# Last adaLN gate projection moved into the second FFN as a three-way bf16 split, with its own pool and deferred schedule

A Trainium2 kernel in Tile, reviewed for correctness before it was run.

## The reference

~~~python
import math
import jax, jax.numpy as jnp
from jax import lax
import numpy as np
D_MODEL = 2048
BATCH = 1
SEQ = 256
DEPTH = 1
DEC_BATCH = 8
DEC_SEQ = 4
PAST_LEN = 2048
PAGE_SIZE = 128
MIX_WIDTH = D_MODEL
POOL_WIDTH = MIX_WIDTH // 2
RET_WIDTH = MIX_WIDTH - POOL_WIDTH
POOL_WINDOWS = (2, 4, 8, 16)
N_POOL_GROUPS = len(POOL_WINDOWS)
POOL_GROUP_DIM = POOL_WIDTH // N_POOL_GROUPS
POOL_BUF = max(POOL_WINDOWS) - 1
RET_HEADS = 4
RET_HEAD_DIM = RET_WIDTH // RET_HEADS
RET_CHUNK = 128
ROPE_BASE = 10000.0
D_FF = 5632
N_MOD = 9
EPS = 1e-6
IN_COLS = POOL_WIDTH + 4 * RET_WIDTH
kernel_name = "hymba_pool_retnet_macaron_adaln_step"
def rmsnorm(x, gain):
    x32 = x.astype(jnp.float32)
    y = x32 * lax.rsqrt(jnp.mean(x32 * x32, axis=-1, keepdims=True) + EPS)
    return (y * gain.astype(jnp.float32)).astype(x.dtype)
def modulate(h, shift, scale):
    return h * (1 + scale[:, None, :]) + shift[:, None, :]
def swiglu(h, w_gate, w_up, w_down):
    return (jax.nn.silu(h @ w_gate) * (h @ w_up)) @ w_down
def rotary(x, pos):
    half = x.shape[-1] // 2
    inv = ROPE_BASE ** (-jnp.arange(half, dtype=jnp.float32) / half)
    ang = pos[:, None] * inv[None, :]
    cos = jnp.cos(ang)[None, :, None, :]
    sin = jnp.sin(ang)[None, :, None, :]
    x1, x2 = x[..., :half], x[..., half:]
    return jnp.concatenate([x1 * cos - x2 * sin, x2 * cos + x1 * sin], axis=-1)
def pool_mixer(u, buf, pos0, pool_w, pool_scale):
    B, T, _ = u.shape
    u32 = u.astype(jnp.float32)
    ue = jnp.concatenate([buf.astype(jnp.float32), u32], axis=1)
    cs = jnp.cumsum(ue, axis=1)
    cs = jnp.concatenate([jnp.zeros_like(cs[:, :1]), cs], axis=1)
    end = POOL_BUF + 1
    pos = jnp.arange(T, dtype=jnp.float32) + pos0
    parts = []
    for g, w in enumerate(POOL_WINDOWS):
        sl = slice(g * POOL_GROUP_DIM, (g + 1) * POOL_GROUP_DIM)
        wsum = cs[:, end:end + T, sl] - cs[:, end - w:end - w + T, sl]
        count = jnp.minimum(pos + 1.0, float(w))
        parts.append(wsum / count[None, :, None] - u32[:, :, sl])
    m = jnp.stack(parts, axis=2)
    out = jnp.einsum('btgc,gcd->btgd', m, pool_w.astype(jnp.float32)).reshape(B, T, POOL_WIDTH)
    out = out * pool_scale.astype(jnp.float32)
    new_buf = ue[:, -POOL_BUF:]
    return out.astype(u.dtype), new_buf.astype(buf.dtype)
def retention(q, k, v, s0, pos0):
    B, T, _ = q.shape
    C = math.gcd(T, RET_CHUNK)
    n = T // C
    pos = jnp.arange(T, dtype=jnp.float32) + pos0
    def heads(t):
        return t.astype(jnp.float32).reshape(B, T, RET_HEADS, RET_HEAD_DIM)
    qh = rotary(heads(q), pos)
    kh = rotary(heads(k), pos) * (RET_HEAD_DIM ** -0.5)
    vh = heads(v)
    def chunks(t):
        return t.reshape(B, n, C, RET_HEADS, RET_HEAD_DIM).transpose(1, 0, 3, 2, 4)
    log_g = jnp.log(1.0 - jnp.power(2.0, -5.0 - jnp.arange(RET_HEADS, dtype=jnp.float32)))
    idx = jnp.arange(C, dtype=jnp.float32)
    diff = idx[:, None] - idx[None, :]
    intra = jnp.where(diff[None] >= 0, jnp.exp(jnp.maximum(diff, 0.0)[None] * log_g[:, None, None]), 0.0)
    q_dec = jnp.exp((idx + 1.0)[None, :] * log_g[:, None])
    k_dec = jnp.exp((C - 1.0 - idx)[None, :] * log_g[:, None])
    c_dec = jnp.exp(C * log_g)
    def step(S, xs):
        qc, kc, vc = xs
        scores = jnp.einsum('bhnd,bhmd->bhnm', qc, kc) * intra[None]
        o = jnp.einsum('bhnm,bhmv->bhnv', scores, vc)
        o = o + jnp.einsum('bhnd,bhdv->bhnv', qc, S) * q_dec[None, :, :, None]
        S = S * c_dec[None, :, None, None] + jnp.einsum('bhmd,bhmv->bhdv', kc * k_dec[None, :, :, None], vc)
        return S, o
    S, o = lax.scan(step, s0.astype(jnp.float32), (chunks(qh), chunks(kh), chunks(vh)))
    o = o.transpose(1, 0, 3, 2, 4).reshape(B, T, RET_HEADS, RET_HEAD_DIM)
    o = o * lax.rsqrt(jnp.mean(o * o, axis=-1, keepdims=True) + EPS)
    return o.reshape(B, T, RET_WIDTH), S.astype(s0.dtype)
def layer(x, c, pool_buf, ret_state, pos0, lw):
    (ada_w, ada_b, norm_ffn1, ffn1_w_gate, ffn1_w_up, ffn1_w_down, norm_mix, w_in, pool_w,
     pool_scale, w_out, norm_ffn2, ffn2_w_gate, ffn2_w_up, ffn2_w_down) = lw
    mods = jax.nn.silu(c) @ ada_w + ada_b
    sh1, sc1, gt1, sh2, sc2, gt2, sh3, sc3, gt3 = jnp.split(mods, N_MOD, axis=-1)
    h = modulate(rmsnorm(x, norm_ffn1), sh1, sc1)
    x = x + 0.5 * gt1[:, None, :] * swiglu(h, ffn1_w_gate, ffn1_w_up, ffn1_w_down)
    h = modulate(rmsnorm(x, norm_mix), sh2, sc2)
    proj = h @ w_in
    u, q, k, v, g = jnp.split(proj, [POOL_WIDTH, POOL_WIDTH + RET_WIDTH, POOL_WIDTH + 2 * RET_WIDTH,
                                     POOL_WIDTH + 3 * RET_WIDTH], axis=-1)
    pool_out, new_buf = pool_mixer(u, pool_buf, pos0, pool_w, pool_scale)
    ret_out, new_state = retention(q, k, v, ret_state, pos0)
    ret_out = (jax.nn.silu(g.astype(jnp.float32)) * ret_out).astype(x.dtype)
    mix = jnp.concatenate([pool_out, ret_out], axis=-1) @ w_out
    x = x + gt2[:, None, :] * mix
    h = modulate(rmsnorm(x, norm_ffn2), sh3, sc3)
    x = x + 0.5 * gt3[:, None, :] * swiglu(h, ffn2_w_gate, ffn2_w_up, ffn2_w_down)
    return x, new_buf, new_state
def trunk(x, c, pool_state, ret_state, pos0, weights, norm_final):
    new_pool, new_ret = [], []
    for l in range(DEPTH):
        lw = tuple(w[l] for w in weights)
        x, pb, rs = layer(x, c, pool_state[l], ret_state[l], pos0, lw)
        new_pool.append(pb)
        new_ret.append(rs)
    y = rmsnorm(x, norm_final)
    return y, jnp.stack(new_pool), jnp.stack(new_ret)
def setup_inputs(seed: int = 0) -> dict:
    key = jax.random.key(seed)
    ks = jax.random.split(key, 24)
    f = jnp.float32
    D, F = D_MODEL, D_FF
    def nrm(k, shape, scale):
        return jax.random.normal(k, shape, f) * scale
    def gain(k, shape):
        return 1.0 + 0.05 * jax.random.normal(k, shape, f)
    return {
        "x_prompt": nrm(ks[0], (BATCH, SEQ, D), 1.0),
        "x_sample": nrm(ks[1], (DEC_BATCH, DEC_SEQ, D), 1.0),
        "c_prompt": nrm(ks[2], (BATCH, D), 1.0),
        "c_sample": nrm(ks[3], (DEC_BATCH, D), 1.0),
        "state_pool": nrm(ks[4], (DEPTH, DEC_BATCH, POOL_BUF, POOL_WIDTH), 1.0),
        "state_ret": nrm(ks[5], (DEPTH, DEC_BATCH, RET_HEADS, RET_HEAD_DIM, RET_HEAD_DIM), 0.5),
        "ada_w": nrm(ks[6], (DEPTH, D, N_MOD * D), 0.3 * D ** -0.5),
        "ada_b": nrm(ks[7], (DEPTH, N_MOD * D), 0.01),
        "norm_ffn1": gain(ks[8], (DEPTH, D)),
        "ffn1_w_gate": nrm(ks[9], (DEPTH, D, F), D ** -0.5),
        "ffn1_w_up": nrm(ks[10], (DEPTH, D, F), D ** -0.5),
        "ffn1_w_down": nrm(ks[11], (DEPTH, F, D), F ** -0.5),
        "norm_mix": gain(ks[12], (DEPTH, D)),
        "w_in": nrm(ks[13], (DEPTH, D, IN_COLS), D ** -0.5),
        "pool_w": nrm(ks[14], (DEPTH, N_POOL_GROUPS, POOL_GROUP_DIM, POOL_GROUP_DIM), POOL_GROUP_DIM ** -0.5),
        "pool_scale": gain(ks[15], (DEPTH, POOL_WIDTH)),
        "w_out": nrm(ks[16], (DEPTH, MIX_WIDTH, D), MIX_WIDTH ** -0.5),
        "norm_ffn2": gain(ks[17], (DEPTH, D)),
        "ffn2_w_gate": nrm(ks[18], (DEPTH, D, F), D ** -0.5),
        "ffn2_w_up": nrm(ks[19], (DEPTH, D, F), D ** -0.5),
        "ffn2_w_down": nrm(ks[20], (DEPTH, F, D), F ** -0.5),
        "norm_final": gain(ks[21], (D,)),
    }
def reference(x_prompt, x_sample, c_prompt, c_sample, state_pool, state_ret,
              ada_w, ada_b, norm_ffn1, ffn1_w_gate, ffn1_w_up, ffn1_w_down,
              norm_mix, w_in, pool_w, pool_scale, w_out,
              norm_ffn2, ffn2_w_gate, ffn2_w_up, ffn2_w_down, norm_final):
    weights = (ada_w, ada_b, norm_ffn1, ffn1_w_gate, ffn1_w_up, ffn1_w_down, norm_mix, w_in,
               pool_w, pool_scale, w_out, norm_ffn2, ffn2_w_gate, ffn2_w_up, ffn2_w_down)
    bp = x_prompt.shape[0]
    pool0 = jnp.zeros((DEPTH, bp, POOL_BUF, POOL_WIDTH), state_pool.dtype)
    ret0 = jnp.zeros((DEPTH, bp, RET_HEADS, RET_HEAD_DIM, RET_HEAD_DIM), state_ret.dtype)
    y_prompt, pool_prompt, ret_prompt = trunk(x_prompt, c_prompt, pool0, ret0, 0, weights, norm_final)
    y_sample, pool_sample, ret_sample = trunk(x_sample, c_sample, state_pool, state_ret, PAST_LEN,
                                              weights, norm_final)
    return (y_prompt, y_sample, pool_prompt, ret_prompt, pool_sample, ret_sample)
_drawn_inputs = setup_inputs
def setup_inputs(seed=0):
    import zlib
    import numpy as np
    out = dict(_drawn_inputs(seed))
    spreads = {}
    factors = {'norm_ffn1': 8.0, 'pool_scale': 35.753, 'norm_ffn2': 8.0}
    for name, (base, spread) in spreads.items():
        noise = np.random.default_rng([zlib.crc32(name.encode()), seed]).standard_normal(out[name].shape)
        drawn = base * np.exp(spread * noise) if base else spread * noise
        out[name] = __import__('jax').numpy.asarray(drawn.astype(out[name].dtype))
    for name, factor in factors.items():
        out[name] = (out[name] * factor).astype(out[name].dtype)
    return out
~~~

## The kernel before

This version passed the check below.

Parts that the change does not touch are left out, as marked.

~~~python
import contextlib
import math
from contextlib import ExitStack
import concourse.bass as bass
import concourse.tile as tile
from concourse import mybir
from concourse._compat import with_exitstack
F32 = mybir.dt.float32
F32R = mybir.dt.float32r
BF16 = mybir.dt.bfloat16
AF = mybir.ActivationFunctionType
ALU = mybir.AluOpType
PSUM = bass.MemoryType.PSUM
P = 128
D = 2048
KT = D // P
SEQ = 256
DB, DS = 8, 4
TS = DB * DS
T = SEQ + TS
F = 5632
FT = F // P
NH, HD = 4, 256
CH = 128
NG = 4
WIN = (2, 4, 8, 16)
BUF = 15
GROUPS = ((0, 1), (1, 2), (2, 3), (3, 4), (4, 6), (6, 8), (8, 12), (12, 16))
PAST = 2048
EPS = 1e-6
NV = 9
C9 = 1 + DB
TB = T + C9 + 1
LOGG = [math.log(1.0 - 2.0 ** (-5 - h)) for h in range(NH)]
CDEC_P = [math.exp(CH * g) for g in LOGG]
CDEC_S = [math.exp(DS * g) for g in LOGG]
SLICES = (1, 2, 3, 4, 6)
SL0 = tuple(sum(SLICES[:i]) for i in range(len(SLICES)))
NSU = 32
ADA_RUN = 4
AHEAD = 1
FSUB = ((0, 16), (16, 32), (32, 44))
EXT_P = BUF + SEQ
EXT_S = BUF + DS
EXT = EXT_P + DB * EXT_S
def _slice_shape(nk):
    ks = 2 if nk % 2 else 1
    return ks, nk * 64 * ks, {1: 8, 2: 4, 3: 2, 4: 2, 6: 1, 8: 1}[nk]
@with_exitstack
def trunk_kernel(ctx: ExitStack, tc: tile.TileContext, a: dict, o: dict):
    nc = tc.nc
    const = ctx.enter_context(tc.tile_pool(name="const", bufs=1))
    act = ctx.enter_context(tc.tile_pool(name="act", bufs=1))
    rawp = ctx.enter_context(tc.tile_pool(name="rawp", bufs=3))
    wp = ctx.enter_context(tc.tile_pool(name="wp", bufs=4))
    blkp = ctx.enter_context(tc.tile_pool(name="blkp", bufs=12))
    sm = ctx.enter_context(tc.tile_pool(name="sm", bufs=1))
    mmp = ctx.enter_context(tc.tile_pool(name="mmp", bufs=4, space=PSUM))
    msp = ctx.enter_context(tc.tile_pool(name="msp", bufs=3, space=PSUM))
    adp = ctx.enter_context(tc.tile_pool(name="adp", bufs=1, space=PSUM))
    V, S, G, PE = nc.vector, nc.scalar, nc.gpsimd, nc.tensor
# ... lines 62 to 65 left out
    def cload(name, shape, eng=None):
        t = const.tile(list(shape), F32, tag=name, name=f"c_{name}")
        (eng or nc.sync).dma_start(out=t, in_=a[name])
        return t
    def blk(shape, dt=F32):
# ... lines 71 to 74 left out
        return blkp.tile(list(shape), dt, tag="blk", name=nm("blk"))
    def mm():
        return mmp.tile([P, 512], F32, tag="mm", name=nm("mm"))
    def ms():
        return msp.tile([P, 512], F32, tag="ms", name=nm("ms"))
    cT = blk([P, KT, C9])
    nc.sync.dma_start(out=cT, in_=a["cT"])
    csil = const.tile([P, KT, 32], F32, tag="csil", name="csil")
    G.memset(csil, 0.0)
    S.activation(out=csil[:, :, 0:C9], in_=cT, func=AF.Silu)
    x = act.tile([P, KT, T], F32, tag="x", name="x")
    hH = act.tile([P, KT, TB], F32R, tag="hH", name="hH")
    hL = act.tile([P, KT, TB], F32R, tag="hL", name="hL")
    mods = act.tile([P, NV, KT, C9], F32, tag="mods", name="mods")
    ident = cload("ident", [P, P], G)
    adab = cload("adab", [P, NV, KT], G)
    gains = cload("gains", [P, 4, KT], G)
    cosT = cload("cosT", [P, T], G)
    sinT = cload("sinT", [P, T], G)
    zero = const.tile([P, 512], BF16, tag="zero", name="zero")
    V.memset(zero, 0.0)
    mean = const.tile([P, 1], F32, tag="mean", name="mean")
    G.memset(mean, 1.0 / D)
    mhalf = const.tile([P, 4], F32, tag="mhalf", name="mhalf")
    G.memset(mhalf, -0.5)
    turned = []
    def ada_steps(ap, nunits, kpu, n, groups, done, ks=1, urgent=False):
        st = {"done": [0] * 4}
        ng = 4 // ks
        def load(i):
            raw = ada_pool[0].tile([P, 16 * P], F32, tag="araw", name=nm("araw"))
            nc.sync.dma_start(out=raw[:, :kpu * ng * n], in_=ap[i])
            return raw
        def unit(i, raw):
            r = raw[:, :kpu * ng * n].rearrange("p (k g n) -> p k g n", k=kpu, g=ng)
            if not any(st["done"]):
                st["ps"] = adp.tile([P, 512], F32, tag="ada", name=nm("aps"))
            ps = st["ps"]
            for k in range(kpu):
                kt = i * kpu + k
                for c in range(ng):
                    g = c * ks + kt % ks
                    st["done"][g] += 1
                    m = PE.matmul(ps[32 * g:32 * g + 32, :n], csil[:, kt, :], r[:, k, c, :],
                                  start=(st["done"][g] == 1), stop=(st["done"][g] == KT // ks),
                                  tile_position=(0, 32 * g))
            if min(st["done"]) == KT // ks:
                with tc.high_priority() if urgent else contextlib.nullcontext():
                    finish()
            return m
        def finish():
            q = n // P
            asb = sm.tile([P, 512], F32, tag="asb", name=nm("asb"))
            S.copy(out=asb[:, :n], in_=st["ps"][:, :n])
            tp = ms()
            for j in range(q):
                turned[:] = [PE.transpose(out=tp[:, j * P:(j + 1) * P], in_=asb[:, j * P:(j + 1) * P], identity=ident)]
            tvs = tp[:, :q * P].rearrange("p (q g k c) -> p k g q c", q=q, g=ng, k=ks)
            tv = tvs[:, 0]
            g = 0
            while g < ng:
                v, t0 = groups[g]
                e = g
                while e < ng and groups[e] == (v, t0 + (e - g) * q):
                    e += 1
                nr = e - g
                dst = mods[:, v, t0:t0 + nr * q, :].rearrange("p (g q) c -> p g q c", q=q)
                b = adab[:, v, t0:t0 + nr * q].rearrange("p (g q) -> p g q", q=q)
                V.tensor_tensor(out=dst, in0=tv[:, g:e, :, 0:C9],
                                in1=b.unsqueeze(3).broadcast_to([P, nr, q, C9]), op=ALU.add)
                if ks == 2:
                    V.tensor_tensor(out=dst, in0=dst, in1=tvs[:, 1, g:e, :, 0:C9], op=ALU.add)
                done(v, t0, nr * q)
                g = e
        return [(lambda i=i: load(i), lambda raw, i=i: unit(i, raw)) for i in range(nunits)]
    def mod_done(v, t0, n):
        m = mods[:, v, t0:t0 + n, :]
        kind, sub = v % 3, v // 3
        if kind == 1:
            V.scalar_tensor_tensor(out=m, in0=m, scalar=1.0,
                                   in1=gains[:, sub, t0:t0 + n].unsqueeze(2).broadcast_to([P, n, C9]),
                                   op0=ALU.add, op1=ALU.mult)
        elif kind == 2 and sub != 1:
            V.tensor_scalar(out=m, in0=m, scalar1=0.5, scalar2=None, op0=ALU.mult)
    slice_steps = []
    for s, nk in enumerate(SLICES):
        ks, n, kpu = _slice_shape(nk)
        slice_steps.append(ada_steps(a[f"ada_s{s}"], KT // kpu, kpu, n,
                                     [(v, SL0[s] + i * n // P) for v in range(2) for i in range(2 // ks)], mod_done, ks, True))
    ada_queue = []
    for v in range(2, NV):
        ada_queue += ada_steps(a["ada_v"][v - 2], KT, 1, 512, [(v, 4 * g) for g in range(4)], mod_done)
    ada_pace = [0.0, 0.0]
    ada_pool = [None]
    loaded = []
    def ada_load(queue=None, n=ADA_RUN):
        q = ada_queue if queue is None else queue
        for _ in range(min(n, len(q))):
            ld, f = q.pop(0)
            loaded.append((ld(), f))
    def ada_fire():
        order = contextlib.nullcontext()
        for raw, f in reversed(loaded):
            with order:
                m = f(raw)
            order = tc.issue_after(m.ins)
        loaded.clear()
    ada_reserve = [KT]
    def ada_next():
        ada_fire()
        if len(ada_queue) > ada_reserve[0]:
            ada_load()
    def ada_need(v):
        while len(ada_queue) + len(loaded) > (NV - 1 - v) * KT:
            if not loaded:
                ada_load()
            ada_next()
    def ada_tick(rate=None):
        ada_pace[0] += ada_pace[1] if rate is None else rate
        if ada_pace[0] >= ADA_RUN and len(ada_queue) > ada_reserve[0]:
            ada_pace[0] -= ADA_RUN
            ada_next()
    def ada_home(scope, phase):
        ada_pool[0] = scope.enter_context(tc.tile_pool(name=f"adaw{phase}", bufs=ADA_RUN))
    def split(raw, lo, hi, step=8 * P):
        H = wp.tile([P, 8 * P], F32R, tag="WH", name=nm("WH"))
        L = wp.tile([P, 8 * P], F32R, tag="WL", name=nm("WL"))
        n = hi - lo
        for i in range(0, n, step):
            e = min(i + step, n)
            cast = S.copy(out=H[:, i:e], in_=raw[:, lo + i:lo + e])
            sub = V.tensor_tensor(out=L[:, i:e], in0=raw[:, lo + i:lo + e], in1=H[:, i:e].bitcast(F32),
                                  op=ALU.subtract)
        last_split[:] = cast, sub
        return H, L
    last_split = []
    def load_unit(ap, nk):
        raw = rawp.tile([P, 16 * P], F32, tag="raw", name=nm("raw"))
        nc.sync.dma_start(out=raw[:, :nk * P], in_=ap)
        w = []
        for lo in range(0, nk, 8):
            hi = min(lo + 8, nk)
            H, L = split(raw, lo * P, hi * P)
            w += [(H[:, k * P:(k + 1) * P], L[:, k * P:(k + 1) * P]) for k in range(hi - lo)]
        return w
    def mm3(ps, w, r, start, stop):
        (wH, wL), (rH, rL) = w, r
        PE.matmul(ps, wH, rH, start=start, stop=False)
        PE.matmul(ps, wH, rL, start=False, stop=False)
        return PE.matmul(ps, wL, rH, start=False, stop=stop)
    ahead = []
    def unit(ap, rhs):
        n = len(rhs)
        w = ahead.pop(0) if ahead else load_unit(ap, n)
        ps = mm()[:, :T]
        for k in range(n):
            mm3(ps, w[k], rhs[k], k == 0, k == n - 1)
        ada_tick()
        for e in list(deferred):
# ... lines 234 to 238 left out
    deferred = []
    def later(n, fn):
        deferred.append([n, fn])
    h_rhs = [(hH[:, k, 0:T], hL[:, k, 0:T]) for k in range(KT)]
    def hilo(H, L, src):
        cast = S.copy(out=H, in_=src)
        sub = V.tensor_tensor(out=L, in0=src, in1=H.bitcast(F32), op=ALU.subtract)
        return cast, sub
    ss = {}
    def square(kt):
        xk = x[:, kt, :]
        if kt == KT - 1:
            ss["q"] = sm.tile([P, T], F32, tag="tmp", name=nm("sq"), bufs=4)
            S.activation(out=ss["q"][:, 0:SEQ], in_=xk[:, 0:SEQ], func=AF.Square)
            V.tensor_tensor(out=ss["q"][:, SEQ:T], in0=xk[:, SEQ:T], in1=xk[:, SEQ:T], op=ALU.mult)
        elif kt == 0:
            ss["t"] = sm.tile([P, T], F32, tag="ssum", name=nm("ssum"))
            S.activation(out=ss["t"], in_=xk, func=AF.Square)
        else:
            q = sm.tile([P, T], F32, tag="tmp", name=nm("sq"), bufs=4)
            S.activation(out=q, in_=xk, func=AF.Square)
            V.tensor_tensor(out=ss["t"], in0=ss["t"], in1=q, op=ALU.add)
    def rstd(between=None, fill=None):
        sp = ms()
        parts = [ss.pop(s) for s in ("t", "q") if s in ss]
        for i, part in enumerate(parts):
            for j in range(3):
                m = PE.matmul(sp[0:96, j:j + 1], part[:, 96 * j:96 * j + 96], mean, start=(i == j == 0),
                          stop=(i == len(parts) - 1 and j == 2))
            if fill is not None:
                with tc.issue_after(m.ins):
                    warm(fill[i])
        r3 = sm.tile([96, 3], F32, tag="r3", name=nm("r3"))
        V.tensor_scalar(out=r3, in0=sp[0:96, 0:3], scalar1=EPS, scalar2=None, op0=ALU.add)
        G.tensor_tensor(out=r3, in0=r3, in1=mhalf[0:96, 0:3], op=ALU.pow)
        order = contextlib.nullcontext() if between is None else tc.issue_after(between().ins)
        rbs = []
        with order:
            for _ in range(1 if fill is None else 2):
                rb = ms()
                for j in range(3):
                    PE.matmul(rb[:, 96 * j:96 * j + 96], r3[:, j:j + 1].broadcast_to([96, P]), ident[0:96, 0:96],
                              start=True, stop=True)
                rbs.append(rb[:, :T])
        return rbs[0] if fill is None else rbs
    def modulate(rb, sub, k0, k1, eng=G):
        n = k1 - k0
        B = mods[:, 3 * sub]
        A = mods[:, 3 * sub + 1]
        t = blk([P, n, T])
        V.tensor_tensor(out=t, in0=x[:, k0:k1, :], in1=rb.unsqueeze(1).broadcast_to([P, n, T]), op=ALU.mult)
        for k in range(k0, k1):
            S.activation(out=t[:, k - k0, 0:SEQ], in_=t[:, k - k0, 0:SEQ], func=AF.Identity,
                         scale=A[:, k, 0:1], bias=B[:, k, 0:1])
        ts_ = t[:, :, SEQ:T].rearrange("p k (b i) -> p k b i", b=DB)
        for m, op in ((A, ALU.mult), (B, ALU.add)):
            eng.tensor_tensor(out=ts_, in0=ts_,
                            in1=m[:, k0:k1, 1:C9].unsqueeze(3).broadcast_to([P, n, DB, DS]), op=op)
        return hilo(hH[:, k0:k1, 0:T], hL[:, k0:k1, 0:T], t)
    def early_shift(sub):
        B = mods[:, 3 * sub]
        for lo, n, src in ((T, C9, B), (T + C9, 1, B[:, :, C9 - 1:C9])):
            hilo(hH[:, :, lo:lo + n], hL[:, :, lo:lo + n], src)
    def early_scale(sub, k):
        A = mods[:, 3 * sub + 1, k]
        u = sm.tile([P, T], F32, tag="tmp", name=nm("u"), bufs=4)
        S.activation(out=u[:, 0:SEQ], in_=x[:, k, 0:SEQ], func=AF.Copy, scale=A[:, 0:1])
        V.tensor_tensor(out=u[:, SEQ:T].rearrange("p (b i) -> p b i", b=DB),
                        in0=x[:, k, SEQ:T].rearrange("p (b i) -> p b i", b=DB),
                        in1=A[:, 1:C9].unsqueeze(2).broadcast_to([P, DB, DS]), op=ALU.mult)
        hilo(hH[:, k, 0:T], hL[:, k, 0:T], u)
    def norm_and_early(sub, aps, after):
        ws = [load_unit(ap, KT) for ap in aps]
        rb = rstd()
        rbs = blk([P, T])
        S.copy(out=rbs, in_=rb)
        pss = [mm() for _ in aps]
        for k in range(KT):
            for w, ps in zip(ws, pss):
# ... lines 318 to 320 left out
        for ps in pss:
            b = sm.tile([P, C9], F32, tag="eb", name=nm("eb"), bufs=2)
            r = sm.tile([P, T], F32, tag="tmp", name=nm("er"), bufs=4)
            V.tensor_copy(out=b, in_=ps[:, T:T + C9])
            V.tensor_tensor(out=r, in0=ps[:, 0:T], in1=rbs, op=ALU.mult)
            V.tensor_scalar(out=r[:, 0:SEQ], in0=r[:, 0:SEQ], scalar1=b[:, 0:1], scalar2=None, op0=ALU.add)
            rv = r[:, SEQ:T].rearrange("p (b i) -> p b i", b=DB)
            V.tensor_tensor(out=rv, in0=rv, in1=b[:, 1:C9].unsqueeze(2).broadcast_to([P, DB, DS]), op=ALU.add)
            res.append(r)
        for k0, k1 in GROUPS:
            modulate(rbs, sub, k0, k1)
        ada_next()
        return res
    def glu(pg, pu, hid, j):
        sg = sm.tile([P, T], F32, tag="tmp", name=nm("sg"), bufs=4)
# ... lines 336 to 338 left out
    def gated_add(ps, gate, dt, sq, nxt=None):
        Gt = mods[:, gate, dt]
        V.scalar_tensor_tensor(out=x[:, dt, 0:SEQ], in0=ps[:, 0:SEQ], scalar=Gt[:, 0:1],
                               in1=x[:, dt, 0:SEQ], op0=ALU.mult, op1=ALU.add)
        t = sm.tile([P, DB, DS], F32, tag="gs", name=nm("gs"), bufs=2)
        V.tensor_tensor(out=t, in0=ps[:, SEQ:T].rearrange("p (b i) -> p b i", b=DB),
                        in1=Gt[:, 1:C9].unsqueeze(2).broadcast_to([P, DB, DS]), op=ALU.mult)
        xs = x[:, dt, SEQ:T].rearrange("p (b i) -> p b i", b=DB)
        V.tensor_tensor(out=xs, in0=xs, in1=t, op=ALU.add)
        if sq and dt == KT - 1:
            square(dt)
        if nxt is not None:
            early_scale(nxt, dt)
        if sq and dt < KT - 1:
            square(dt)
        if gate == 8 and sq:
            S.activation(out=x[:, dt, :], in_=x[:, dt, :], func=AF.Copy, scale=gains[:, 3, dt:dt + 1])
    def ffn(gu, dn, gate, pre=None, early=None, nxt=None):
        for si, (f0, f1) in enumerate(FSUB):
            hid = []
            def slot(f):
                while len(hid) <= (f - f0) // 4:
                    hid.append((blk([P, 4, T], F32R), blk([P, 4, T], F32R)))
                return hid[(f - f0) // 4], (f - f0) % 4
            first = f0
# ... lines 364 to 386 left out
    def fetch(s, ld):
        nk = SLICES[s]
        nu = 2 * (8 // nk)
        raw = rawp.tile([P, 16 * P], F32, tag="raw", name=nm("sraw"))
# ... lines 391 to 423 left out
    rbs = const.tile([P, T], F32, tag="rbs", name="rbs")
# ... lines 425 to 428 left out
    def start_units(slot):
        accs = [blk([P, 4, T]) for _ in range(NSU // 4)]
        last = len(SLICES) - 1
        for s, nk in enumerate(SLICES):
# ... lines 433 to 444 left out
            for ld in range(nld):
# ... lines 446 to 451 left out
                for hf in range(2):
                    if pre:
                        H, L = pre.pop(0)
                    else:
                        with ExitStack() as behind:
# ... lines 457 to 459 left out
                            H, L = split(raw, hf * uph * nk * P, (hf + 1) * uph * nk * P)
# ... lines 461 to 485 left out
    UQ, UK, UV, UG = 8, 16, 24, 32
# ... lines 487 to 489 left out
    mix = mix_scope.enter_context(tc.tile_pool(name="mix", bufs=1))
    def mload(name, shape):
        t = mix.tile(list(shape), F32, tag=name, name=f"c_{name}")
# ... lines 493 to 503 left out
    def rot(dst, p0, p1):
        t1 = sm.tile([P, T], F32, tag="tmp", name=nm("rt"), bufs=4)
        t2 = sm.tile([P, T], F32, tag="tmp", name=nm("rt"), bufs=4)
# ... lines 507 to 544 left out
    def head_scores(hd, qk, vq, sc):
# ... lines 546 to 551 left out
        for j in range(4):
            s = mix.tile([P, 2, 2, HD], F32, tag="s0", name=nm("s0"), bufs=4)
# ... lines 554 to 571 left out
        for c in range(2):
            for dt in range(2):
                PE.transpose(out=psK[:, c * 256 + dt * P:c * 256 + (dt + 1) * P],
                             in_=kT[:, dt, c * CH:(c + 1) * CH], identity=ident)
        V.tensor_scalar(out=kv[:, 0:512], in0=psK, scalar1=kdec[:, hd:hd + 1], scalar2=None, op0=ALU.mult)
        for c in range(2):
            for dt in range(2):
                PE.transpose(out=psV[:, c * 256 + dt * P:c * 256 + (dt + 1) * P],
                             in_=vT[:, dt, c * CH:(c + 1) * CH], identity=ident)
        S.copy(out=kv[:, 512:1024], in_=psV)
        psD = ms()
        for dt in range(2):
            PE.transpose(out=psD[0:96, dt * P:(dt + 1) * P], in_=k3[:, dt].rearrange("p r t -> p (r t)"), identity=ident)
            PE.transpose(out=psD[0:96, 256 + dt * P:256 + (dt + 1) * P], in_=v3[:, dt].rearrange("p r t -> p (r t)"),
                         identity=ident)
        kst = mix.tile([96, HD], F32R, tag="kst", name=nm("kst"))
        vst = mix.tile([96, HD], F32R, tag="vst", name=nm("vst"))
        vs = mix.tile([TS, HD], F32, tag="vs", name=nm("vs"))
        S.activation(out=kst, in_=psD[0:96, 0:HD], func=AF.Copy, scale=kdecs[:, hd:hd + 1])
        V.scalar_tensor_tensor(out=kst[64:96], in0=psD[64:96, 0:HD], scalar=kdecs[64:96, hd:hd + 1],
                               in1=kst[64:96].bitcast(F32), op0=ALU.mult, op1=ALU.subtract)
        S.copy(out=vst, in_=psD[0:96, HD:2 * HD])
        V.tensor_tensor(out=vst[32:64], in0=psD[32:64, HD:2 * HD], in1=vst[32:64].bitcast(F32), op=ALU.subtract)
        S.copy(out=vs, in_=psD[0:TS, HD:2 * HD])
        later(1, lambda: head_out(hd, vq, sc, kv, kst, vst, vs, s0))
    def head_out(hd, vq, sc, kv, kst, vst, vs, s0):
        qm = vq[:, 2:4, :]
# ... lines 599 to 605 left out
        SF = st[:, 512:1024].rearrange("p (d v) -> p d v", d=2)
        psS = ms()
        for dt in range(2):
            PE.matmul(psS[:, dt * HD:(dt + 1) * HD], kn[:, 0, dt * P:(dt + 1) * P], vn[:, 0, :], start=True, stop=True)
        V.tensor_copy(out=st[:, 0:512], in_=psS)
        psS2 = ms()
        for dt in range(2):
            PE.matmul(psS2[:, dt * HD:(dt + 1) * HD], kn[:, 1, dt * P:(dt + 1) * P], vn[:, 1, :], start=True, stop=True)
        V.scalar_tensor_tensor(out=st[:, 512:1024], in0=st[:, 0:512], scalar=CDEC_P[hd], in1=psS2,
                               op0=ALU.mult, op1=ALU.add)
        G.dma_start(out=o["rp"][hd], in_=SF)
        on = blk([P, 4 * T])
        rsq = sm.tile([P, 4], F32, tag="rsq", name=nm("rsq"))
        rs = sm.tile([P, 4], F32, tag="rs", name=nm("rs"))
        psO = ms()
        PE.matmul(psO[:, 0:HD], sT[:, 0, :], vn[:, 0, :], start=True, stop=True)
        PE.matmul(psO[:, HD:2 * HD], sT[:, 1, :], vn[:, 1, :], start=True, stop=False)
        for dt in range(2):
            PE.matmul(psO[:, HD:2 * HD], qd[:, dt, :], S1[:, dt, :], start=False, stop=(dt == 1))
        psP = ms()
        for g in range(4):
            PE.matmul(psP[32 * g:32 * g + 32, 0:HD], sTs[:, 32 * g:32 * g + 32], vs, start=True, stop=False,
                      tile_position=(0, 32 * g))
        for i in range(2):
            for dt in range(2):
                for g in range(4):
                    b = 2 * g + i
                    PE.matmul(psP[32 * g:32 * g + 32, 0:HD], qm[:, dt, 32 * b:32 * b + 32],
                              s0[g][:, i, dt, :], start=False, stop=(i == 1 and dt == 1),
                              tile_position=(0, 32 * g))
        S.copy(out=on[:, 0:512], in_=psO)
        S.copy(out=on[:, 512:768], in_=psP[:, 0:HD])
        for j in range(3):
            S.activation(out=on[:, 768:1024], in_=on[:, j * HD:(j + 1) * HD], func=AF.Square,
                         accum_out=rsq[:, j:j + 1])
        V.tensor_scalar(out=rs[:, 0:3], in0=rsq[:, 0:3], scalar1=1.0 / HD, scalar2=EPS, op0=ALU.mult, op1=ALU.add)
        G.tensor_tensor(out=rs[:, 0:3], in0=rs[:, 0:3], in1=mhalf[:, 0:3], op=ALU.pow)
        for j in range(3):
            V.tensor_scalar(out=on[:, j * HD:(j + 1) * HD], in0=on[:, j * HD:(j + 1) * HD],
                            scalar1=rs[:, j:j + 1], scalar2=None, op0=ALU.mult)
        later(1, lambda: head_ret(hd, on))
        for j in range(4):
            later(1 + j // 2, lambda j=j: head_state(hd, j, kst, vst, s0[j]))
    def head_ret(hd, on):
        psT, psU = ms(), ms()
        for dt in range(2):
            for c in range(2):
                PE.transpose(out=psT[:, dt * SEQ + c * CH:dt * SEQ + (c + 1) * CH],
                             in_=on[:, c * HD + dt * P:c * HD + (dt + 1) * P], identity=ident)
        for dt in range(2):
            PE.transpose(out=psU[:, dt * 160:dt * 160 + P],
                         in_=on[:, 2 * HD + dt * P:2 * HD + (dt + 1) * P], identity=ident)
        rt = retT[hd // 2][:, 2 * (hd % 2):2 * (hd % 2) + 2, :]
        S.copy(out=rt[:, :, 0:SEQ], in_=psT.rearrange("p (d n) -> p d n", d=2))
        for dt in range(2):
            V.tensor_copy(out=rt[:, dt, SEQ:T].rearrange("p (g i) -> p g i", g=4),
                          in_=psU[:, dt * 160:(dt + 1) * 160].rearrange("p (g z) -> p g z", z=40)[:, :, 0:8])
    def head_state(hd, j, kst, vst, s0):
        vm = mix.tile([96, 2, HD], F32R, tag="vm", name=nm("vm"), bufs=2)
        V.tensor_tensor(out=vm, in0=vst.bitcast(F32).unsqueeze(1).broadcast_to([96, 2, HD]),
                        in1=bmask[:, 2 * j:2 * j + 2].unsqueeze(2).broadcast_to([96, 2, HD]), op=ALU.mult)
        for dt in range(2):
            pz = ms()
            PE.matmul(pz, kst[:, dt * P:(dt + 1) * P], vm.rearrange("p b v -> p (b v)"), start=True, stop=True)
            V.scalar_tensor_tensor(out=s0[:, :, dt, :], in0=s0[:, :, dt, :], scalar=CDEC_S[hd],
                                   in1=pz.rearrange("p (b v) -> p b v", b=2), op0=ALU.mult, op1=ALU.add)
        G.dma_start(out=o["rs"][hd, j], in_=s0)
    for hd in range(NH):
# ... lines 674 to 676 left out
    def pool_group(g, w):
        ue = blk([P, 4 * T])
        ext = ue[:, 0:2 * EXT].rearrange("p (d e) -> p d e", d=2)
        stg = ue[:, 2 * EXT:2 * EXT + 2 * DB * BUF].rearrange("p (d b i) -> p d b i", d=2, b=DB)
        nc.sync.dma_start(out=ue[:, 2 * EXT:2 * EXT + 2 * DB * BUF], in_=a["spool"][:, g, :])
        G.memset(ext[:, :, 0:BUF], 0.0)
        for ct in range(2):
            exs = ext[:, ct, EXT_P:EXT].rearrange("p (b e) -> p b e", b=DB)
            G.tensor_copy(out=exs[:, :, 0:BUF], in_=stg[:, ct])
        for ct in range(2):
            u = unit(wi[2 * g + ct], h_rhs)
            exs = ext[:, ct, EXT_P:EXT].rearrange("p (b e) -> p b e", b=DB)
            S.copy(out=ext[:, ct, BUF:EXT_P], in_=u[:, 0:SEQ])
            S.copy(out=exs[:, :, BUF:EXT_S], in_=u[:, SEQ:T].rearrange("p (b i) -> p b i", b=DB))
        mo = blk([P, 4 * T])
        m = mo[:, 0:2 * T].rearrange("p (d t) -> p d t", d=2)
# ... lines 693 to 698 left out
        cur, sh = ext, 1
        while sh < w:
            nx = blk([P, 2, EXT])
            lo = 2 * sh - 1
            V.tensor_tensor(out=nx[:, :, lo:EXT], in0=cur[:, :, lo:EXT], in1=cur[:, :, lo - sh:EXT - sh], op=ALU.add)
            cur, sh = nx, 2 * sh
        V.scalar_tensor_tensor(out=m[:, :, 0:SEQ], in0=cur[:, :, BUF:EXT_P], scalar=1.0 / w,
                               in1=ext[:, :, BUF:EXT_P], op0=ALU.mult, op1=ALU.subtract)
        for ct in range(2):
            exs = ext[:, ct, EXT_P:EXT].rearrange("p (b e) -> p b e", b=DB)
            cus = cur[:, ct, EXT_P:EXT].rearrange("p (b e) -> p b e", b=DB)
            V.scalar_tensor_tensor(out=m[:, ct, SEQ:T].rearrange("p (b i) -> p b i", b=DB),
                                   in0=cus[:, :, BUF:EXT_S], scalar=1.0 / w, in1=exs[:, :, BUF:EXT_S],
                                   op0=ALU.mult, op1=ALU.subtract)
        V.tensor_tensor(out=m[:, :, 0:w - 1], in0=cur[:, :, BUF:BUF + w - 1],
                        in1=rcnt[:, g, 0:w - 1].unsqueeze(1).broadcast_to([P, 2, w - 1]), op=ALU.mult)
        V.tensor_tensor(out=m[:, :, 0:w - 1], in0=m[:, :, 0:w - 1], in1=ext[:, :, BUF:BUF + w - 1], op=ALU.subtract)
        mHL = blk([P, 4, T], F32R)
        hilo(mHL[:, 0:2, :], mHL[:, 2:4, :], m)
        if g % 2 == 0:
            mixH[g // 2] = blk([P, 4, T], F32R)
            mixL[g // 2] = blk([P, 4, T], F32R)
        pwt = blk([P, 2, 2, 2, P], F32R)
        raw = rawp.tile([P, 16 * P], F32, tag="raw", name=nm("raw"))
        nc.sync.dma_start(out=raw[:, 0:512], in_=a["poolw"][g])
        hilo(pwt[:, 0], pwt[:, 1], raw[:, 0:512].rearrange("p (c d n) -> p c d n", c=2, d=2))
        later(2, lambda: pool_out(g, pwt, mHL))
    def pool_out(g, pwt, mHL):
        for dt in range(2):
            ps = mm()[:, :T]
            for ct in range(2):
                mm3(ps, (pwt[:, 0, ct, dt, :], pwt[:, 1, ct, dt, :]), (mHL[:, ct, :], mHL[:, 2 + ct, :]), ct == 0, ct == 1)
            j = 2 * g + dt
            H, L = mixH[j // 4][:, j % 4, :], mixL[j // 4][:, j % 4, :]
            S.activation(out=H, in_=ps, func=AF.Copy, scale=pscale[:, j:j + 1])
            V.scalar_tensor_tensor(out=L, in0=ps, scalar=pscale[:, j:j + 1], in1=H.bitcast(F32),
                                   op0=ALU.mult, op1=ALU.subtract)
    for g, w in enumerate(WIN):
        pool_group(g, w)
    for i in range(2):
        mixH[2 + i] = blk([P, 4, T], F32R)
        mixL[2 + i] = blk([P, 4, T], F32R)
    for j in range(8):
        ps = unit(wi[UG + j], h_rhs)
        sg = sm.tile([P, T], F32, tag="tmp", name=nm("sg"), bufs=4)
        S.activation(out=sg, in_=ps, func=AF.Silu)
        V.tensor_tensor(out=sg, in0=sg, in1=retT[j // 4][:, j % 4, :], op=ALU.mult)
        hilo(mixH[2 + j // 4][:, j % 4, :], mixL[2 + j // 4][:, j % 4, :], sg)
    mix_scope.close()
    home = ExitStack()
    ada_home(home, 2)
    ada_reserve[0] = 0
    ada_load()
    early_shift(2)
    rhs = [(mixH[i // 4][:, i % 4, :], mixL[i // 4][:, i % 4, :]) for i in range(KT)]
    for dt in range(KT):
        ps = unit(a["wout"][dt], rhs)
        gated_add(ps, 5, dt, True, 2)
    ada_pace[:] = 0.0, 0.4
    early = norm_and_early(2, [a["gu2"][0], a["gu2"][1]], [a["gu2"][2], a["gu2"][3]][:AHEAD])
    ffn(a["gu2"], [a["dn2_0"], a["dn2_1"], a["dn2_2"]], 8, early=early)
    home.close()
    rb, rb2 = rstd(fill=(2, 5))
    rbs = sm.tile([P, T], F32, tag="tmp", name="rbs2", bufs=4)
    S.copy(out=rbs, in_=rb2)
    for i, (k0, k1, e) in enumerate(((0, 1, V), (1, 2, V), (4, 6, G), (2, 4, V), (9, 11, G), (6, 9, V), (14, 16, G),
                                     (11, 14, V))):
        n = k1 - k0
        y = blk([P, n, T])
        e.tensor_tensor(out=y, in0=x[:, k0:k1, :], in1=(rbs if e is G else rb).unsqueeze(1).broadcast_to([P, n, T]),
                        op=ALU.mult)
        (nc.sync, nc.scalar)[i % 2].dma_start(out=o["yT"][:, k0:k1, :], in_=y)
_OUTS = {
    "yT": (P, KT, T),
    "pb": (NG, P, 270),
    "rp": (NH, P, 2, HD),
    "rs": (NH, 4, P, 2, 2, HD),
}
def _shape_constants():
    import numpy as np
    f = np.float32
    c = {"ident": np.eye(P, dtype=f)}
    inv = (10000.0 ** (-np.arange(P) / P)).astype(f)
    pos = np.concatenate([np.arange(SEQ), np.tile(PAST + np.arange(DS), DB)]).astype(f)
    ang = (inv[:, None] * pos[None, :]).astype(f)
    c["cosT"], c["sinT"] = np.cos(ang), np.sin(ang)
    lg = np.array(LOGG)
    i = np.arange(CH)
    d = i[None, :] - i[:, None]
    m = np.where(d >= 0, 1.0, 0.0)[:, None, :] * np.exp(np.maximum(d, 0)[:, None, :] * lg[None, :, None]) / 16
    c["maskT"] = m.astype(f)
    j = np.arange(TS)
    ds_ = (j % DS)[None, :] - (j % DS)[:, None]
    same = (j // DS)[None, :] == (j // DS)[:, None]
    sm = np.where(same & (ds_ >= 0), 1.0, 0.0)[:, None, :] * np.exp(np.maximum(ds_, 0)[:, None, :] * lg[None, :, None]) / 16
    grp = (j // 8)[None, :] == np.arange(4)[:, None]
    c["smask"] = (sm[:, :, None, :] * grp[None, None]).reshape(TS, NH, 4 * TS).astype(f)
    qd = np.concatenate([np.exp((i + 1)[None, :] * lg[:, None]), np.exp((j % DS + 1)[None, :] * lg[:, None])], axis=1)
    c["qdec"] = np.broadcast_to(qd[None], (P, NH, CH + TS)).astype(f)
    c["kdec"] = (np.exp((CH - 1 - i)[:, None] * lg[None, :]) / 16).astype(f)
    ks = np.exp((DS - 1 - j % DS)[:, None] * lg[None, :]) / 16
    c["kdecs"] = np.tile(ks, (3, 1)).astype(f)
    b = (j // DS)[:, None] == np.arange(DB)[None, :]
    c["bmask"] = np.tile(b, (3, 1)).astype(f)
    rc = np.zeros((NG, 16))
    for g, w in enumerate(WIN):
        rc[g] = 1.0 / np.minimum(np.arange(16) + 1, w)
    c["rcnt"] = np.broadcast_to(rc[None], (P, NG, 16)).astype(f)
    return c
def _arrange(inputs):
# ... lines 809 to 814 left out
    ca = np.concatenate([g["c_prompt"], g["c_sample"]], axis=0)
    a["cT"] = ca.T.reshape(KT, P, C9).transpose(1, 0, 2)
    ada = g["ada_w"][0].reshape(KT, P, NV, D)
    for s, nk in enumerate(SLICES):
        ks, n, kpu = _slice_shape(nk)
        ng = 4 // ks
        sl = ada[:, :, 0:2, SL0[s] * P:(SL0[s] + nk) * P].reshape(KT // kpu, kpu, P, ng * n)
        a[f"ada_s{s}"] = sl.transpose(0, 2, 1, 3).reshape(KT // kpu, P, kpu * ng * n)
        gu = [g["ffn1_w_gate"][0], g["ffn1_w_up"][0]]
# ... lines 824 to 826 left out
        a[f"gu1_s{s}"] = w.transpose(0, 2, 1, 3).reshape(NSU // nu, P, nu * nk * P)
    a["ada_v"] = ada[:, :, 2:, :].transpose(2, 0, 1, 3)
    a["adab"] = g["ada_b"][0].reshape(NV, KT, P).transpose(2, 0, 1)
    gs = np.stack([g["norm_ffn1"][0], g["norm_mix"][0], g["norm_ffn2"][0], g["norm_final"]])
    a["gains"] = gs.reshape(4, KT, P).transpose(2, 0, 1)
# ... lines 832 to 834 left out
    for i in (1, 2):
        gt, up = cols(g[f"ffn{i}_w_gate"][0]), cols(g[f"ffn{i}_w_up"][0])
        a[f"gu{i}"] = np.stack([gt, up], axis=1).reshape(2 * FT, P, KT * P)
        dn = g[f"ffn{i}_w_down"][0].reshape(FT, P, KT, P)
        for s, (f0, f1) in enumerate(FSUB):
            a[f"dn{i}_{s}"] = dn[f0:f1].transpose(2, 1, 0, 3).reshape(KT, P, (f1 - f0) * P)
    a["win"] = cols(g["w_in"][0]).reshape(40, P, KT * P)
# ... lines 842 to 847 left out
def kernel(**inputs):
# ... lines 849 to 854 left out
    for k, v in arr.items():
        arrays[f"in_{k}_dram"] = v
        a[k] = nc.dram_tensor(f"in_{k}_dram", v.shape, mybir.dt.from_np(v.dtype), kind="ExternalInput").ap()
    o = {}
    for i, (k, shape) in enumerate(_OUTS.items()):
        o[k] = nc.dram_tensor(f"out_{i}_dram", shape, F32, kind="ExternalOutput").ap()
    with tile.TileContext(nc) as tc:
        trunk_kernel(tc, a, o)
    r = run_bass_kernel_spmd(nc, [arrays], core_ids=[0]).results[0]
# ... lines 864 to 872 left out
~~~

## The change

The modulation vector for the second FFN's gate (v = 8) leaves the fp32 adaLN queue and gets a path of its own. Both the SiLU-activated conditioning and the weight rows are split into three bf16 parts. The three conditioning parts sit side by side in the 32 stationary columns, so three bf16 passes over the weights cover every cross product at close to fp32 accuracy. The row-block loads, splits and matmuls are spread over the second FFN's weight units with `later`, and they reuse the SBUF that the old adaLN staging pool held.

~~~diff
--- before.py
+++ after.py
@@ -161,9 +161,9 @@
         ks, n, kpu = _slice_shape(nk)
         slice_steps.append(ada_steps(a[f"ada_s{s}"], KT // kpu, kpu, n,
                                      [(v, SL0[s] + i * n // P) for v in range(2) for i in range(2 // ks)], mod_done, ks, True))
     ada_queue = []
-    for v in range(2, NV):
+    for v in range(2, NV - 1):
         ada_queue += ada_steps(a["ada_v"][v - 2], KT, 1, 512, [(v, 4 * g) for g in range(4)], mod_done)
     ada_pace = [0.0, 0.0]
     ada_pool = [None]
     loaded = []
@@ -178,15 +178,15 @@
             with order:
                 m = f(raw)
             order = tc.issue_after(m.ins)
         loaded.clear()
-    ada_reserve = [KT]
+    ada_reserve = [0]
     def ada_next():
         ada_fire()
         if len(ada_queue) > ada_reserve[0]:
             ada_load()
     def ada_need(v):
-        while len(ada_queue) + len(loaded) > (NV - 1 - v) * KT:
+        while len(ada_queue) + len(loaded) > max(NV - 2 - v, 0) * KT:
             if not loaded:
                 ada_load()
             ada_next()
     def ada_tick(rate=None):
@@ -746,17 +746,74 @@
         hilo(mixH[2 + j // 4][:, j % 4, :], mixL[2 + j // 4][:, j % 4, :], sg)
     mix_scope.close()
     home = ExitStack()
     ada_home(home, 2)
-    ada_reserve[0] = 0
     ada_load()
     early_shift(2)
     rhs = [(mixH[i // 4][:, i % 4, :], mixL[i // 4][:, i % 4, :]) for i in range(KT)]
     for dt in range(KT):
         ps = unit(a["wout"][dt], rhs)
         gated_add(ps, 5, dt, True, 2)
-    ada_pace[:] = 0.0, 0.4
     early = norm_and_early(2, [a["gu2"][0], a["gu2"][1]], [a["gu2"][2], a["gu2"][3]][:AHEAD])
+    home.close()
+    home = ExitStack()
+    parted = home.enter_context(tc.tile_pool(name="parted", bufs=1))
+    cbf = parted.tile([P, KT, 32], BF16, tag="cbf", name="cbf")
+    cres = parted.tile([P, KT, C9], F32, tag="cres", name="cres")
+    V.memset(cbf, 0.0)
+    V.tensor_copy(out=cres, in_=csil[:, :, 0:C9])
+    for i in range(3):
+        part = cbf[:, :, i * C9:(i + 1) * C9]
+        V.tensor_copy(out=part, in_=cres)
+        if i < 2:
+            V.tensor_tensor(out=cres, in0=cres, in1=part, op=ALU.subtract)
+    lastv = {"parts": []}
+    def part_load(kt):
+        lastv["raw"] = raw = parted.tile([P, 16 * P], F32, tag="praw", name=nm("praw"))
+        nc.sync.dma_start(out=raw, in_=a["ada_v"][NV - 3][kt])
+    def part_split(kt):
+        raw = lastv["raw"]
+        parts = [parted.tile([P, 16 * P], BF16, tag="part", name=nm("part"), bufs=6) for _ in range(3)]
+        for c in (slice(0, 8 * P), slice(8 * P, 16 * P)):
+            r = raw[:, c]
+            hi, mid, lo = (t[:, c] for t in parts)
+            S.copy(out=hi, in_=r)
+            V.tensor_tensor(out=r, in0=r, in1=hi, op=ALU.subtract)
+            S.copy(out=mid, in_=r)
+            V.tensor_tensor(out=lo, in0=r, in1=mid, op=ALU.subtract)
+        lastv["parts"].append((kt, parts))
+    def part_fire():
+        order = contextlib.nullcontext()
+        for kt, parts in lastv["parts"]:
+            if kt == 0:
+                lastv["ps"] = adp.tile([P, 512], F32, tag="ada", name=nm("aps"))
+            ps = lastv["ps"]
+            for i, part in enumerate(parts):
+                with order:
+                    for g in range(4):
+                        m = PE.matmul(ps[32 * g:32 * g + 32, :], cbf[:, kt, :], part[:, 512 * g:512 * (g + 1)],
+                                      start=(kt == 0 and i == 0), stop=(kt == KT - 1 and i == 2),
+                                      tile_position=(0, 32 * g))
+                order = tc.issue_after(m.ins)
+        lastv["parts"].clear()
+        if kt == KT - 1:
+            asb = sm.tile([P, 512], F32, tag="asb", name=nm("asb"))
+            S.copy(out=asb, in_=ps)
+            tp = ms()
+            for j in range(4):
+                PE.transpose(out=tp[:, j * P:(j + 1) * P], in_=asb[:, j * P:(j + 1) * P], identity=ident)
+            tv = tp.rearrange("p (q g c) -> p g q c", q=4, g=4)
+            dst = mods[:, NV - 1, :, :].rearrange("p (g q) c -> p g q c", q=4)
+            b = adab[:, NV - 1, :].rearrange("p (g q) -> p g q", q=4).unsqueeze(3).broadcast_to([P, 4, 4, C9])
+            for i in range(3):
+                V.tensor_tensor(out=dst, in0=tv[:, :, :, i * C9:(i + 1) * C9], in1=b if i == 0 else dst, op=ALU.add)
+            mod_done(NV - 1, 0, KT)
+    for kt in range(KT):
+        at = 6 + 4 * kt
+        later(at, lambda kt=kt: part_load(kt))
+        later(at + 2, lambda kt=kt: part_split(kt))
+        if kt % 2:
+            later(at + 4, part_fire)
     ffn(a["gu2"], [a["dn2_0"], a["dn2_1"], a["dn2_2"]], 8, early=early)
     home.close()
     rb, rb2 = rstd(fill=(2, 5))
     rbs = sm.tile([P, T], F32, tag="tmp", name="rbs2", bufs=4)
~~~

## The check

The check is the build for the chip, then a run in the instruction-level simulator with its race detector on. The run must end, and the outputs must be finite and agree with the reference within bounds. The ways it can end:

A. it passes
B. a data race: two accesses to the same memory (SBUF, PSUM or DRAM) that nothing orders, a PSUM bank conflict among them
C. a semaphore race: a wait that different increments can meet, or an increment or clear that is not ordered with a wait and can change what the wait sees
D. deadlock or hang: instructions wait on each other for ever, whether the build finds the cycle, the simulator stops, or the run times out
E. NaN or inf turns up in an output or on the way
F. wrong values: finite, but they differ from the reference by more than the check allows
G. a read of memory that was never written or still holds another tile's data, or an access out of bounds
H. the build refuses the kernel: no space, an operand or instruction that the hardware rules do not allow, or a check of the builder such as low-precision accumulation
I. the chip stops the program with an error

## The review, before the run

**Queue bookkeeping.** `for v in range(2, NV - 1)` leaves 96 entries. Reserve `[0]` and `max(NV - 2 - v, 0) * KT` shift every earlier threshold by exactly 16. Where the old code reached phase 2 with 16 queued and none loaded, the new code has none of either. The `ada_load()` and the `ada_next()` in `norm_and_early` then do nothing. `ada_need(8)` returns at once and no longer guarantees anything about gate 8. Safe as bookkeeping.

**Indices.** `a["ada_v"][NV - 3]` is entry 6, which is v = 8. `cbf` columns 0–26 hold the three parts of `csil`, and the memset zeroes columns 27–31. The view `"p (q g c) -> p g q c"` gives c = 32, and tile index 4g+q matches weight column 512g+128q. Summing three 9-column slices and then calling `mod_done(NV - 1, 0, KT)` is right.

**Numerics.** Three bf16 parts on each side keep about 24 bits, and accumulation is fp32. Safe.

**PSUM.** The `adp` bank has no other user by then. Each 32-partition quadrant gets one `start` at kt = 0, i = 0. The Trainium skill's PSUM page limits the clear to the bank and the quadrants written, so the four column groups are independent. Safe.

**Buffers in flight.** `praw` has one slot: load at 6+4kt, split at 8+4kt, next load at 10+4kt. `part` has six slots, three per kt, fired after each odd kt before the next split. The entries due at one count run in append order, so fire precedes the next load. The `issue_after` edges follow program order. No cycle found.

**Space.** `parted` needs 8192 + 6·4096 + 1024 + 576 = 34368 bytes per partition against 32768 for the old staging pool. The extra 1.6 KB is small, but the slack is not visible.

**When gate 8 is written and when it is read.** This deserves the least trust.

- A deferred entry counts calls of `unit`. The last fire is for kt = 15 at `at + 4` = 6 + 60 + 4 = 70. Only that call writes `mods[:, 8]`.
- `ffn` walks `FSUB = ((0, 16), (16, 32), (32, 44))`, and `hid` is rebuilt for each sub-block. Sub-block 0 has 32 gate/up units, two of them already done in `norm_and_early`, so 30 remain. Its 16 down units are therefore units 31 to 46.
- Each down unit should end in `gated_add(ps, 8, dt, sq)`, which reads `Gt = mods[:, gate, dt]`. The `sq` argument and the test `gate == 8 and sq` only make sense if `gated_add` also runs for the earlier sub-blocks with `sq` false.
- Holding back the down projection is not possible. A 16-wide sub-block takes 8 of the 12 `blkp` slots, so two cannot be live together.
- The old pace agrees: 4 row blocks fired in `norm_and_early`, and the other 12 at 0.4 per unit span 30 units.

At unit 30 only kt 0 to 5 have been fired. `gated_add` at unit 31 reads `mods[:, 8, 0]` some 39 units before its first write.

Tile orders by traced program order, so the late write only becomes a write-after-read and cannot feed the earlier read. There is no race to report. `mods` is one `act` tile with bufs=1 whose other vectors are written, so its slot exists. The v = 8 bytes have never been written and hold the simulator's NaN fill. `x[:, dt, 0:SEQ] = ps * Gt + x` turns NaN, and so does the sample half. Every later norm and `yT` inherit it.

The schedule would fit if all 86 remaining gate/up units preceded any down unit, but the sub-blocks prevent that. The visible symptom should be NaN on the way. The same cause could instead be reported as an unwritten read.

Chances: A 0.08, B 0.02, C 0.01, D 0.04, E 0.45, F 0.04, G 0.25, H 0.10, I 0.01.

Forecast: E

## The result

The version read memory that it had not written, or went out of bounds.

~~~text
RuntimeError: Attempt to read data for sbuf tensor mods_90 (id: 11) accessed memory that's uninitialized
~~~

## The repair

A later version passed the same check. Against the failing version:

~~~diff
--- before.py
+++ after.py
@@ -173,31 +173,30 @@
             ld, f = q.pop(0)
             loaded.append((ld(), f))
     def ada_fire():
         order = contextlib.nullcontext()
         for raw, f in reversed(loaded):
             with order:
                 m = f(raw)
             order = tc.issue_after(m.ins)
         loaded.clear()
-    ada_reserve = [0]
     def ada_next():
         ada_fire()
-        if len(ada_queue) > ada_reserve[0]:
+        if ada_queue:
             ada_load()
     def ada_need(v):
         while len(ada_queue) + len(loaded) > max(NV - 2 - v, 0) * KT:
             if not loaded:
                 ada_load()
             ada_next()
     def ada_tick(rate=None):
         ada_pace[0] += ada_pace[1] if rate is None else rate
-        if ada_pace[0] >= ADA_RUN and len(ada_queue) > ada_reserve[0]:
+        if ada_pace[0] >= ADA_RUN and ada_queue:
             ada_pace[0] -= ADA_RUN
             ada_next()
     def ada_home(scope, phase):
         ada_pool[0] = scope.enter_context(tc.tile_pool(name=f"adaw{phase}", bufs=ADA_RUN))
     def split(raw, lo, hi, step=8 * P):
         H = wp.tile([P, 8 * P], F32R, tag="WH", name=nm("WH"))
         L = wp.tile([P, 8 * P], F32R, tag="WL", name=nm("WL"))
         n = hi - lo
         for i in range(0, n, step):
@@ -740,28 +739,18 @@
         mixL[2 + i] = blk([P, 4, T], F32R)
     for j in range(8):
         ps = unit(wi[UG + j], h_rhs)
         sg = sm.tile([P, T], F32, tag="tmp", name=nm("sg"), bufs=4)
         S.activation(out=sg, in_=ps, func=AF.Silu)
         V.tensor_tensor(out=sg, in0=sg, in1=retT[j // 4][:, j % 4, :], op=ALU.mult)
         hilo(mixH[2 + j // 4][:, j % 4, :], mixL[2 + j // 4][:, j % 4, :], sg)
     mix_scope.close()
     home = ExitStack()
-    ada_home(home, 2)
-    ada_load()
-    early_shift(2)
-    rhs = [(mixH[i // 4][:, i % 4, :], mixL[i // 4][:, i % 4, :]) for i in range(KT)]
-    for dt in range(KT):
-        ps = unit(a["wout"][dt], rhs)
-        gated_add(ps, 5, dt, True, 2)
-    early = norm_and_early(2, [a["gu2"][0], a["gu2"][1]], [a["gu2"][2], a["gu2"][3]][:AHEAD])
-    home.close()
-    home = ExitStack()
     parted = home.enter_context(tc.tile_pool(name="parted", bufs=1))
     cbf = parted.tile([P, KT, 32], BF16, tag="cbf", name="cbf")
     cres = parted.tile([P, KT, C9], F32, tag="cres", name="cres")
     V.memset(cbf, 0.0)
     V.tensor_copy(out=cres, in_=csil[:, :, 0:C9])
     for i in range(3):
         part = cbf[:, :, i * C9:(i + 1) * C9]
         V.tensor_copy(out=part, in_=cres)
         if i < 2:
@@ -802,23 +791,29 @@
             for j in range(4):
                 PE.transpose(out=tp[:, j * P:(j + 1) * P], in_=asb[:, j * P:(j + 1) * P], identity=ident)
             tv = tp.rearrange("p (q g c) -> p g q c", q=4, g=4)
             dst = mods[:, NV - 1, :, :].rearrange("p (g q) c -> p g q c", q=4)
             b = adab[:, NV - 1, :].rearrange("p (g q) -> p g q", q=4).unsqueeze(3).broadcast_to([P, 4, 4, C9])
             for i in range(3):
                 V.tensor_tensor(out=dst, in0=tv[:, :, :, i * C9:(i + 1) * C9], in1=b if i == 0 else dst, op=ALU.add)
             mod_done(NV - 1, 0, KT)
     for kt in range(KT):
-        at = 6 + 4 * kt
+        at = 1 + 5 * kt // 2
         later(at, lambda kt=kt: part_load(kt))
         later(at + 2, lambda kt=kt: part_split(kt))
         if kt % 2:
             later(at + 4, part_fire)
+    early_shift(2)
+    rhs = [(mixH[i // 4][:, i % 4, :], mixL[i // 4][:, i % 4, :]) for i in range(KT)]
+    for dt in range(KT):
+        ps = unit(a["wout"][dt], rhs)
+        gated_add(ps, 5, dt, True, 2)
+    early = norm_and_early(2, [a["gu2"][0], a["gu2"][1]], [a["gu2"][2], a["gu2"][3]][:AHEAD])
     ffn(a["gu2"], [a["dn2_0"], a["dn2_1"], a["dn2_2"]], 8, early=early)
     home.close()
     rb, rb2 = rstd(fill=(2, 5))
     rbs = sm.tile([P, T], F32, tag="tmp", name="rbs2", bufs=4)
     S.copy(out=rbs, in_=rb2)
     for i, (k0, k1, e) in enumerate(((0, 1, V), (1, 2, V), (4, 6, G), (2, 4, V), (9, 11, G), (6, 9, V), (14, 16, G),
                                      (11, 14, V))):
         n = k1 - k0
         y = blk([P, n, T])
~~~

## Which parts matter

Each of these was run through the same check:

- the repair without its part at lines 182 to 185 (from `ada_reserve = [0]`) of the failing version: passed the check
- the repair without its part at lines 749 to 758 (from `ada_home(home, 2)`) of the failing version: gave wrong values ("output 0 (1, 256, 2048): relative error 4.205e-01 (under 2e-2 is asked for); farthest at (0, 21, 116): 4.185016632080078 for -0.029155690222978592 / output 1 (8, 4, 2048): relative error 4.257e-01 (under 2e-2 is asked for); farthest at (6, 2, 197): -1.466383457183838 for 1.7959338426589966 / output 2 (1, 1, 15, 1024): relative error 1.297e-06 (under 2e-2 is asked for); farthest at (0, 0, 10, 913): 0.6100039482116699 for 0.6099978089332581")
- only the part of the repair at lines 194 to 194 (from `if ada_pace[0] >= ADA_RUN and len(ada_queue) > ada_reserve[0]:`) of the failing version: read memory that it had not written, or went out of bounds, as before
- only the part of the repair at lines 749 to 758 (from `ada_home(home, 2)`) of the failing version: read memory that it had not written, or went out of bounds, as before
- only the part of the repair at lines 811 to 811 (from `at = 6 + 4 * kt`) of the failing version: read memory that it had not written, or went out of bounds, as before
- only the part of the repair at lines 816 to 816 (from `ffn(a["gu2"], [a["dn2_0"], a["dn2_1"], a["dn2_2"]], 8, early=early)`) of the failing version: read memory that it had not written, or went out of bounds, as before

## Why

**The fault.** The change gives the second FFN's gate, `mods[:, NV - 1]`, a new producer and schedules it too late for its first reader.

The only writer left is the block under `if kt == KT - 1:` in `part_fire`. It is reached through `later(at + 4, part_fire)` with `at = 6 + 4 * kt`. For kt = 15 that is 6 + 60 + 4 = 70. A deferred entry counts calls of `unit`, and the entries are registered after `norm_and_early`, directly before `ffn`. The gate is therefore first written at about the seventieth unit of `ffn`.

`ffn` does not run all its gate and up units first. It walks `FSUB = ((0, 16), (16, 32), (32, 44))`. The first sub-block has 32 gate and up units. Two are passed in as `early`, which leaves 30. Its 16 down units follow as units 31 to 46, and each result goes to `gated_add`, which takes `Gt = mods[:, gate, dt]`. At unit 30 the matmuls have been fired only for kt 0 to 5, so nothing of gate 8 stands in `mods`.

Tile orders accesses as the code traces them. A write traced after the read cannot feed it, and there is no race to report. The simulator stops at the read of `mods_90`. The message does not say which vector of `mods` or which of the two reads in `gated_add` it was.

`ada_need` no longer covers the gate either. With v = 8 out of `ada_queue`, the threshold `max(NV - 2 - v, 0) * KT` is 0 for v = 8, so `ada_need(8)` can only empty the queue of the other vectors.

**What cures it.** Two parts work together.

- Line 811 becomes `at = 1 + 5 * kt // 2`, which puts the last fire at 38 + 4 = 42.
- The out-projection and `norm_and_early` move from lines 749 to 758 to just before `ffn` at line 816, so the entries are registered before the 16 `wout` units. Then 16 + 30 = 46 units precede the first down unit, and 42 fits.

Neither half is enough. Line 811 alone gives 42 against 30, and it failed as before. The insertion at 816 alone keeps 70 against 46, and it also failed as before. The whole move with the old spacing was not run, but the same 70 against 46 speaks against it.

Taking the old copy out at lines 749 to 758 is the other half of the move, not the cure of the read. Without it the read was no longer refused. By the code, the out-projection loop then ran twice, adding to `x` each time, and outputs 0 and 1 were about 42% off, while output 2, the pool state, agreed. That deletion alone failed as before, but it also drops the out-projection, so it says little.

This is a cure and not a silencing: the gate is written before any traced read, and the outputs agree with the reference.

**What has nothing to do with it.** The removal of `ada_reserve` is tidying. The repair passed with lines 182 to 185 left as they were, and line 194 alone changed nothing.

**Not settled.** The body of `ffn` and the countdown in `unit` are left out above. The unit numbers rest on `FSUB`, on `early`, and on how well they fit the runs.

## On a chip

Yes, it would do harm: by the code, the first sub-block's down projection would be scaled by whatever bytes stood in `mods[:, 8]`, and all 16 rows of `x` would carry that into `yT`. Nothing shown says what those bytes hold on a chip or that it would raise an error, so the likely symptom is wrong output without a warning. This rests on the traced order in the code.

## The review in hindsight

The review named the cause and chose another letter. Its deciding step was to turn the deferral into a unit count, 70 for the last fire, and to set it against "30 remain", the units before the first down projection. The two single-part runs and the repair agree with that count.

The step that cost the letter is "hold the simulator's NaN fill. `x[:, dt, 0:SEQ] = ps * Gt + x` turns NaN". It assumed that the read would go through and that only its result would be noticed. The review itself added that the same cause "could instead be reported as an unwritten read". A read of never-written SBUF comes before any NaN it produces, so that report was the earlier one. The run shows that the simulator objects at the read.

One supporting remark claims more than the code shows. It says that the other 12 row blocks "at 0.4 per unit span 30 units". `ada_tick` fires only while `ada_queue` is longer than the reserve, so the last loaded run is not fired by a tick once the queue is empty. The callers of `ada_need` are left out above. The verdict did not depend on this.

## What to carry to other kernels

When a value gets a new producer on a deferred schedule, work out the step of its last write and compare it with the step of its first read. Count the consumer loop as it is blocked, not as a whole: here the first of three sub-blocks reads the gate after 30 units, although `ffn` has many more. Tile orders what the code traces, so a write traced after its reader is not a race: where nothing wrote the bytes of an SBUF tile before, as here, the simulator can report an unwritten read, and where an older value of the same tile stands there, the reader takes that value. When a value leaves a queue, check whether the guard that drained the queue before use still covers it.
